# A change to a kernel

A Trainium2 kernel in raw Bass. Each change is traced through the code before it is run; then its result is given, and at the end why.

## The inputs

From the reference program:

~~~python
D_MODEL = 1024
BATCH = 1
SEQ = 512
DEPTH = 1
CTX_LEN = 256
GRID_W = 64
CHUNK = 64
EPS = 1e-6
GLA_HEADS = 4
GLA_DK = 64
GLA_DV = 128
GLA_INNER = GLA_HEADS * GLA_DV
GLA_RANK = 16
GLA_GATE_NORM = 16.0
SSD_HEADS = 8
SSD_P = 64
SSD_N = 64
SSD_GROUPS = 2
SSD_INNER = SSD_HEADS * SSD_P
SSD_CONV_DIM = SSD_INNER + 2 * SSD_GROUPS * SSD_N
CONV_K = 3
D_MIX = GLA_INNER + SSD_INNER
D_FF = -(-8 * D_MODEL // (3 * 256)) * 256
PROJ_SIZES = (GLA_HEADS * GLA_DK, GLA_HEADS * GLA_DK, GLA_INNER, GLA_INNER, 2 * GLA_RANK,
              SSD_INNER, SSD_CONV_DIM, 2 * SSD_HEADS)
D_IN_PROJ = sum(PROJ_SIZES)
PROJ_SPLITS = tuple(int(s) for s in np.cumsum(PROJ_SIZES)[:-1])
DEPTH_2 = 2
N_BRANCH = 4
BRANCH_WIDTH = 256
HEAD_DIM = 64
N_HEADS = BRANCH_WIDTH // HEAD_DIM
MLA_Q_RANK = 256
MLA_KV_RANK = 128
MLA_NOPE_DIM = 64
MLA_ROPE_DIM = 32
MLA_V_DIM = BRANCH_WIDTH // N_HEADS
ROPE_BASE = 10000.0
CONV_CH = BRANCH_WIDTH
CONV_WIDTH = 31
FORGET_BIAS_INIT = 3.0
TOP_K = 2
def setup_inputs(seed=0):
    out = dict(first_inputs(seed))
    for name, value in second_inputs(seed + 1).items():
        if name != "x":
            out[name + "_2"] = value
    return out
def setup_inputs(seed=0):
    import zlib
    import numpy as np
    out = dict(_drawn_inputs(seed))
    spreads = {}
    factors = {'conv_b': 4.02,
     'gla_bg_f': 2.769,
     'gla_bg_b': 2.969,
     'b_gate_2': 8.0,
     'b_forget_2': 56.232,
     'mla_q_norm_2': 8.0,
     'mla_kv_norm_2': 8.0,
     'conv_b_2': 6.546,
     'conv_ln_g_2': 7.291,
     'conv_ln_b_2': 8.0,
     'b_router_group_2': 4.623,
     'b_router_expert_2': 6.121}
    for name, (base, spread) in spreads.items():
        noise = np.random.default_rng([zlib.crc32(name.encode()), seed]).standard_normal(out[name].shape)
        drawn = base * np.exp(spread * noise) if base else spread * noise
        out[name] = jnp.asarray(drawn.astype(out[name].dtype))
    for name, factor in factors.items():
        out[name] = (out[name] * factor).astype(out[name].dtype)
    return out
~~~

## The kernel

This version passes the check below. Parts that the changes do not touch are left out, as marked.

~~~python
from contextlib import ExitStack, contextmanager
import numpy as np
import concourse.bass as bass
from concourse import mybir
F32 = mybir.dt.float32
F32R = mybir.dt.float32r
I32 = mybir.dt.int32
U32 = mybir.dt.uint32
ALU = mybir.AluOpType
ACT = mybir.ActivationFunctionType
AX = mybir.AxisListType
P = 128
D = 1024
KD = D // P
LAT, CTX = 512, 256
LT, CT = LAT // P, CTX // P
NT = LT + CT
HB = 512
EPS_A = 1e-6
GH, GK, GV = 4, 64, 128
GR = 16
# ... lines 22 to 26 left out
ROWS, GW = LAT // 64, 64
CONV_T = 6
C_Q, C_V, C_R, C_LR, C_Z, C_X, C_DT = 0, 512, 1024, 1536, 1568, 2080, 2848
# ... lines 30 to 49 left out
SLOTS = 4
# ... lines 51 to 53 left out
def build(nc, t):
    with ExitStack() as ctx:
# ... lines 56 to 61 left out
        def S(name):
            table = ring_sems if name in RING else layer_sems if inside["now"] else block_sems
            if name not in table:
                spare = [s for n, s in block_sems.items() if n not in taken] if table is layer_sems else []
                if spare:
                    n = next(n for n in block_sems if n not in taken)
                    taken.add(n)
                    table[name] = block_sems[n]
                else:
                    table[name] = ctx.enter_context(nc.semaphore(name if table is not layer_sems else "layer_" + name))
            return table[name]
# ... lines 73 to 79 left out
        ps = ctx.enter_context(nc.psum_tensor("banks", [P, 8, HB], F32))
# ... lines 81 to 89 left out
        ident_r = sb("ident", [P, P], F32R)
        ident = ident_r[:, :].bitcast(F32)
# ... lines 92 to 95 left out
        ones = sb("ones", [P, P])
# ... lines 97 to 100 left out
        one_c = sb("one_c", [P, 1])
# ... lines 102 to 124 left out
        def mm(out, pairs):
            pairs = list(pairs)
            for i, (l, r) in enumerate(pairs):
                last = nc.tensor.matmul(out, l, r, start=(i == 0), stop=(i == len(pairs) - 1))
            return last
# ... lines 130 to 137 left out
        def slot(n):
            return ring[n % SLOTS][:, :, :]
        def mm3(out, terms, start, stop):
            terms = list(terms)
            for i, (lh, ll, rh, rl) in enumerate(terms):
                nc.tensor.matmul(out, lh, rh, start=start and i == 0, stop=False)
                nc.tensor.matmul(out, lh, rl, start=False, stop=False)
                last = nc.tensor.matmul(out, ll, rh, start=False, stop=stop and i == len(terms) - 1)
            return last
# ... lines 147 to 154 left out
        def slot_lo(n):
            return ring_r[n % SLOTS][:, :, :]
        def split_hi(act, n, q, it, s):
# ... lines 158 to 160 left out
            nc.scalar.activation(hi_unit(s[1]), unit_of(ring, n, q), ACT.Copy).then_inc(S("unit_hi"), 1)
        def split_lo(dve, n, q, s):
            dve.wait_ge(S("unit_hi"), s[0] + 1)
            nc.vector.tensor_tensor(unit_of(ring_r, n, q), unit_of(ring, n, q), hi_unit(s[1]).bitcast(F32), ALU.subtract).then_inc(S("unit_lo"), 1)
# ... lines 165 to 167 left out
        def parts_lo(dve, name, hi, src, lo, at=0):
            for i, (h, x, l) in enumerate(zip(hi, src, lo)):
                dve.wait_ge(S(name + "_hi"), at + i + 1)
                nc.vector.tensor_tensor(l, x, h.bitcast(F32), ALU.subtract).then_inc(S(name + "_lo"), 1)
        def load(sp, n, it, halves):
            sp.wait_ge(S("chunk_free"), n + 1 + SLOTS * it)
            for dst, src in halves:
                sp.dma_start(dst, src).then_inc(S(f"chunk_in{n % SLOTS}"), 16)
        def landed(pe, n, it):
            pe.wait_ge(S(f"chunk_in{n % SLOTS}"), 32 * (n // SLOTS + 1) + 32 * it)
        def wsplit(n, src, width):
            v = src.rearrange("(k p) n -> p k n", p=P)
            s = slot(n)
            h = KD // 2
            return [(s[:, 0:h, 0:width], v[:, 0:h, :]), (s[:, h:KD, 0:width], v[:, h:KD, :])]
        def A(at, *shape):
            return cut(at, *shape)[0]
        def A_r(at, *shape):
            return cut(at, *shape, of=arena_r)[0]
# ... lines 187 to 189 left out
        post_diag = A(2048, 2 * KD, P)
        sq_junk = A(8192, D)
        mod_rows = A(9216, 2, HB)
        pair_sum = A(10240, 2)
        x_hat = A(14336, NT, D)
        x_ctx = A(20480, CT, D)
        mod_tmp = A(22528, P)
        gain_tmp = A(22656, P)
        convw_tmp = A(22784, P)
        c_silu = A(22928, KD, 2)
        qk = A(2048, NT, 512)
        v_gla = A(5120, NT, 512)
        r_silu = A(8192, LT, 512)
        z_silu = A(10240, LT, 512)
        g_log = A(12288, NT, 512)
        dt_sp = A(15360, NT, 16)
        dt_a = A(15456, NT, 16)
        a_neg = A(15552, 16)
# ... lines 208 to 214 stand in the diff
        sp_t2 = A(24212, 512)
        conv_lat = [A(23172, LAT)] + [img[:, k, :, :].rearrange("p a b -> p (a b)")[:, 0:LAT] for k in range(CONV_T - 1)]
        conv_ctx = [A(24724, CTX)] + [line[:, k, 0:CTX] for k in range(CONV_T - 1)]
        xbc = hT[:, 0:CONV_T, :]
        xb_tok = A(15616, NT, 640)
        y_gla = A(19456, LT, 512)
        g_half = A(21504, 256)
        g_dist = A(21760, 256)
        g_eq = A(22016, 256)
        g_ek = A(22272, 256)
        g_q = A(22528, 256)
# ... lines 226 to 232 left out
        def flat(mem, at, *shape):
            v = mem[:, at:at + int(np.prod(shape))]
            return v if len(shape) == 1 else v.rearrange("p (a b) -> p a b", a=shape[0])
        hT_end = hT[:, CONV_T:KD, :].rearrange("p k n -> p (k n)")
        hT_front = hT[:, 0:CONV_T, :].rearrange("p k n -> p (k n)")
        lent = ring[LENT % SLOTS][:, :, :].rearrange("p k n -> p (k n)")
# ... lines 239 to 268 left out
        convw_c = cols[:, 118:172]
        def consts_pool(pool):
            g = nc.gpsimd
            ident, causal = A(24000, P), A(24128, P)
# ... lines 273 to 301 left out
        def mod_act(act):
# ... lines 303 to 311 left out
            nc.scalar.activation(c_silu, ps[:, 5, 0:16].rearrange("p (r k) -> p k r", r=2), ACT.Silu).then_inc(S("cond_silu"), 1)
            nc.scalar.activation(c_parts[:, :, 0:2], ps[:, 5, 0:16].rearrange("p (r k) -> p k r", r=2), ACT.Silu).then_inc(S("cond_hi"), 1)
            for u in range(MOD_UNITS):
                landed(act, N_MOD + u, 0)
                for h in range(2):
                    if u:
                        act.wait_ge(S("mod_used"), 2 * (u - 1) + h + 1)
                    nc.scalar.activation(mod_hi[h], mod_half(ring, u, h), ACT.Copy).then_inc(S("mod_hi"), 1)
# ... lines 320 to 325 left out
                if u == 3 + NT:
                    nc.scalar.activation(stat[:, 8:8 + NT], stat[:, 0:NT], ACT.Sqrt, bias=eps_a[:, :], scale=1.0 / D).then_inc(S("pre_rms"), 1)
        def mod_pe(pe):
            pe.sem_inc(S("chunk_free"), SLOTS)
            pe.wait_ge(S("cond_in"), 48)
            nc.tensor.transpose(ps[:, 5, 0:64], mod_tmp[0:64, :], ident[0:64, 0:64]).then_inc(S("cond_acc"), 1)
# ... lines 332 to 356 left out
            nc.tensor.transpose(ps[:, 7, 64:118], convw_tmp[0:54, :], ident[0:54, 0:54]).then_inc(S("cols_acc"), 1)
        def mod_dve(dve):
# ... lines 359 to 362 left out
            V.tensor_tensor(c_parts[:, :, 2:4], c_silu, c_parts[:, :, 0:2].bitcast(F32), ALU.subtract).then_inc(S("cond_lo"), 1)
# ... lines 364 to 368 left out
            def low(u, h):
                dve.wait_ge(S("mod_hi"), 2 * u + h + 1)
                V.tensor_tensor(mod_half(ring_r, u, h), mod_half(ring, u, h), mod_hi[h].bitcast(F32), ALU.subtract).then_inc(S("mod_lo"), 1)
# ... lines 372 to 397 left out
            for r, chunk, g in ((0, 1, 0), (1, 1, 0), (0, 4, 8)):
                at = 48 * r + 8 * chunk
# ... lines 400 to 416 left out
        def rms_act(act, name, rows, junk):
# ... lines 418 to 421 left out
            nc.scalar.activation(stat[:, 8:8 + n], stat[:, 0:n], ACT.Sqrt, bias=eps_a[:, :], scale=1.0 / D).then_inc(S(name + "_rms"), 1)
        def rms_dve(dve, name, rows, dst, head, at, count):
# ... lines 424 to 429 left out
            for i, row in list(enumerate(rows))[at:at + count]:
                V.tensor_scalar(dst[:, i, :], row, stat[:, 16 + i:17 + i], None, ALU.mult).then_inc(S(name + "_hat"), 1)
        def turn_pe(pe, name, src, tiles, need, bank0=0, nk=KD, nb=2):
# ... lines 433 to 435 left out
            for k in range(nk):
                for t0 in range(0, tiles, 4):
                    if g >= nb:
                        pe.wait_ge(S(name + "_free"), g - nb + 1)
                    for i in range(t0, min(t0 + 4, tiles)):
                        last = nc.tensor.transpose(ps[:, bank0 + g % nb, (i - t0) * P:(i - t0 + 1) * P],
                                                   src[:, i, k * P:(k + 1) * P], ident[:, :])
                    last.then_inc(S(name + "_acc"), 1)
                    g += 1
        def turn_act(act, name, tiles, write, bank0=0, nk=KD):
# ... lines 446 to 452 left out
        def x_turn_pe(pe, name, need, i, bank):
            pe.wait_ge(S(need), i + 1)
            for k in range(KD):
                last = nc.tensor.transpose(ps[:, bank + k // 4, (k % 4) * P:(k % 4 + 1) * P], x_res[:, i, k * P:(k + 1) * P], ident[:, :])
            last.then_inc(S(name + "_acc"), 1)
        def x_turn_act(act, name, i, bank):
            act.wait_ge(S(name + "_acc"), i + 1)
            nc.scalar.activation(hT[:, :, tok_of(i)], ps[:, bank:bank + 2, :].rearrange("p a (b n) -> p (a b) n", n=P), ACT.Copy).then_inc(S(name + "_free"), 1)
        def modulated(chunk):
            def write(k, t0, w, src):
                r = 48 if t0 >= LT else 0
                return nc.scalar.activation(hT[:, k, t0 * P:t0 * P + w], src, ACT.Identity,
                                            scale=cols[:, r + 8 * (chunk + 1) + k:r + 8 * (chunk + 1) + k + 1],
                                            bias=cols[:, r + 8 * chunk + k:r + 8 * chunk + k + 1])
# ... lines 467 to 480 stand in the diff
            n = N_IN + 1
            load(sp, n, 0, [
                (slot(n)[:, :, 0:272], w[:, C_X + HB:C_DT + 16].rearrange("(k p) n -> p k n", p=P)),
                (slot(n)[:, :, 272:304], w[:, C_LR:C_LR + 32].rearrange("(k p) n -> p k n", p=P))])
# ... lines 485 to 559 stand in the diff
                A_(sp_t1[:, 0:96], dt_sp.rearrange("p a b -> p (a b)"), ACT.Abs)
                act.drain()
                A_(sp_t1[:, 0:96], sp_t1[:, 0:96], ACT.Exp, scale=-1.0)
# ... lines 563 to 604 stand in the diff
                        V.tensor_scalar(conv_ctx[k], src, wcol, None, ALU.mult)
# ... lines 606 to 615 stand in the diff
            dve.drain()
            V.tensor_scalar(sp_t2[:, 0:96], sp_t2[:, 0:96], -1.0, 1e-30, ALU.add, ALU.max)
            dve.drain()
            V.reciprocal(sp_t2[:, 0:96], sp_t2[:, 0:96])
            dve.drain()
            V.tensor_tensor(sp_t2[:, 0:96], sp_t2[:, 0:96], sp_t1[:, 0:96], ALU.mult)
            V.tensor_tensor(sp_t2[:, 96:192], sp_t1[:, 0:96], sp_t1[:, 0:96], ALU.mult)
            dve.drain()
            V.tensor_tensor(sp_t2[:, 0:96], sp_t2[:, 0:96], sp_t1[:, 96:192], ALU.mult)
            V.tensor_tensor(sp_t2[:, 96:192], sp_t1[:, 0:96], sp_t2[:, 96:192], ALU.subtract)
            dve.drain()
            V.tensor_tensor(sp_t2[:, 0:96], sp_t2[:, 0:96], sp_t2[:, 96:192], ALU.max)
            dve.drain()
            V.scalar_tensor_tensor(flat, flat, 0.0, sp_t2[:, 0:96], ALU.max, ALU.add)
            dve.drain()
            V.scalar_tensor_tensor(dt_a, dt_sp, -1.0, a_neg[:, None, :].to_broadcast([P, NT, 16]), ALU.mult, ALU.mult)
        SCAN = [(0, 4), (0, 5), (0, 0), (0, 1), (0, 2), (0, 3), (1, 5), (1, 4), (1, 3), (1, 2), (1, 1), (1, 0)]
        up_to = (u_le, u_ge)
        def ssd_prep_pe(pe):
            for i in range(NT):
# ... lines 636 to 638 left out
                for k in range(4):
                    nc.tensor.transpose(ps[:, b, k * P:(k + 1) * P], xbc[:, k, tok_of(i)], ident[:, :])
                nc.tensor.transpose(ps[:, b + 1, 0:P], xbc[:, 4, tok_of(i)], ident[:, :]).then_inc(S("xb_acc"), 1)
            pe.wait_ge(S("cz_full"), 1)
            for i in range(LT):
                if i >= 2:
                    pe.wait_ge(S("sc_free"), i - 1)
                for g in range(SG):
                    last = mm(ps[:, 4 + i % 2, g * P:(g + 1) * P], [(xbc[:, 4, tok_of(i)], s_cz[:, g, tok_of(i)])])
# ... lines 648 to 669 left out
        def scan_pe(pe):
            m = 0
            def sums(n):
# ... lines 673 to 681 left out
                mm(ps[:, 3, 8:16], [(ones[:, :], a)]).then_inc(S("ssd_cum"), 1)
# ... lines 683 to 690 left out
            for n, (d, i) in enumerate(SCAN):
                lat = i < LT
# ... lines 693 to 704 left out
                mm(ps[:, 6, :], [(xb_tok[:, i, 512:640], s_xw)]).then_inc(S("ssd_bx"), 1)
# ... lines 706 to 730 left out
        def scan_act(act):
# ... lines 732 to 735 left out
            for n, (d, i) in enumerate(SCAN):
                lat = i < LT
# ... lines 738 to 743 left out
                A_(g_ecol, ps[:, 7, 0:2], ACT.Exp, scale=0.5 / GATE_NORM).then_inc(S("gla_half"), 1)
# ... lines 745 to 750 left out
                A_(s_sm[:, 32:40], s_sm[:, 8:16], ACT.Exp).then_inc(S("ssd_small"), 1)
                act.wait_ge(S("gla_dist"), n + 1)
                A_(g_eq, g_dist, ACT.Exp, scale=1.0 / GATE_NORM)
                A_(g_ek, g_dist, ACT.Exp, scale=-1.0 / GATE_NORM).then_inc(S("gla_exp"), 1)
                act.wait_ge(S("ssd_wd"), n + 1)
                A_(s_sm[:, 24:32], s_sm[:, 24:32], ACT.Exp).then_inc(S("ssd_wexp"), 1)
                if lat:
                    act.wait_ge(S("ssd_seg"), m)
                    A_(s_l, ps[:, 4:6, :].rearrange("p a (h k) -> p (a h) k", k=P), ACT.Exp).then_inc(S("ssd_l"), 1)
# ... lines 760 to 770 left out
        def scan_dve(dve):
# ... lines 772 to 774 left out
            for n, (d, i) in enumerate(SCAN):
                lat = i < LT
# ... lines 777 to 794 left out
                V.tensor_tensor(g_dist, ps[:, 0, 0:256], g_half, ALU.subtract).then_inc(S("gla_dist"), 1)
# ... lines 796 to 798 left out
                V.tensor_tensor(s_sm[:, 24:32], s_sm[:, 8:16], s_sm[:, 0:8], ALU.subtract).then_inc(S("ssd_wd"), 1)
# ... lines 800 to 852 left out
        def merge_pool(pool):
            g = nc.gpsimd
            pool.wait_ge(S("merge_in"), 32)
            for i in range(LT):
                g.tensor_tensor(v3(r_silu[:, i, :], GV), v3(r_silu[:, i, :], GV), norm_rows[:, None, 0:128].to_broadcast([P, GH, GV]), ALU.mult).then_inc(S("merge_r"), 1)
        def merge_dve(dve):
# ... lines 859 to 861 left out
            def gated(i):
# ... lines 863 to 867 left out
                V.tensor_tensor(y, y, z_silu[:, i, :], ALU.mult).then_inc(S("merge_y"), 1)
            def scaled(i):
# ... lines 870 to 876 left out
                for g in range(SG):
                    at = slice(256 * g, 256 * (g + 1))
# ... lines 879 to 886 left out
        def merge_act(act):
            A_ = nc.scalar.activation
            def rooted(i):
# ... lines 890 to 896 left out
                A_(mstat[:, 28 + 6 * i:30 + 6 * i], mstat[:, 6 * i + 4:6 * i + 6], ACT.Sqrt, bias=eps_a[:, :], scale=1.0 / 256).then_inc(S("merge_rms"), 1)
# ... lines 898 to 904 left out
        def o_turned(act, i):
            for b in range(2):
                act.wait_ge(S("o_turn_acc"), 2 * i + b + 1)
                nc.scalar.activation(hT[:, 4 * b:4 * b + 4, tok_of(i)], ps[:, 2 * i + b, :].rearrange("p (k n) -> p k n", n=P), ACT.Copy).then_inc(S("o_turn_free"), 1)
# ... lines 909 to 913 left out
        def out_pe(pe):
# ... lines 915 to 920 left out
            def product(i):
                pe.wait_ge(S("o_turn_free"), 2 * i + 2)
                for j in range(2):
                    if i == 0:
                        landed(pe, N_OUT + j, 0)
                    mm(ps[:, 2 * i + j, :], [(hT[:, k, tok_of(i)], slot(N_OUT + j)[:, k, :]) for k in range(KD)]).then_inc(S("mix_acc"), 1)
# ... lines 927 to 942 left out
        def post_root(act, name, i):
            nc.scalar.activation(stat[:, 40 + i:41 + i], stat[:, 36 + i:37 + i], ACT.Identity, bias=eps_a[:, :], scale=1.0 / D)
            act.drain()
            nc.scalar.activation(stat[:, 8 + i:9 + i], stat[:, 32 + i:33 + i], ACT.Sqrt, bias=stat[:, 40 + i:41 + i], scale=1.0 / D).then_inc(S(name + "_rms"), 1)
# ... lines 947 to 955 left out
        def out_act(act):
            for i in range(LT):
# ... lines 958 to 966 left out
                nc.scalar.activation(stat[:, 20 + i:21 + i], stat[:, i:i + 1], ACT.Sqrt, bias=eps_a[:, :], scale=1.0 / D).then_inc(S("ffn_rms"), 1)
# ... lines 968 to 979 left out
        def up_sp(sp):
            for it, u in rounds(sp, UP, SLOTS):
                n = N_GU + u if not isinstance(it, int) else N_GU + it * SLOTS + u
                r = it if not isinstance(it, int) else 0
                at = bass.ds(it * (SLOTS * 256) + u * 256, 256)
# ... lines 985 to 988 left out
        def up_pe(pe):
            pe.wait_ge(S("ffn_turn_free"), KD)
            pe.sem_inc(S("unit_used"), 2)
            for it, u in rounds(pe, UP, SLOTS):
                n, r = up_chunk(it, u)
                for q in range(4):
                    pe.wait_ge(S("up_x_lo"), 2 * q + 2)
                    pe.wait_ge(S("unit_lo"), it * (4 * SLOTS) + 4 * u + q + 1)
                    for f in range(2):
                        b = 4 * (u % 2) + 2 * f
                        if q == 0:
                            pe.wait_ge(S("ffn_free"), it * (2 * SLOTS) + 2 * u + f + 1)
                        for m in range(2):
                            c0 = 256 * m + P * f
# ... lines 1003 to 1012 left out
        def up_act(act):
# ... lines 1014 to 1016 left out
            for it, u in rounds(act, UP, SLOTS):
# ... lines 1018 to 1022 left out
                for f in range(2):
# ... lines 1024 to 1026 left out
                    nc.scalar.activation(ffn_sil[:, f, :], ps[:, 4 * (u % 2) + 2 * f, :], ACT.Silu).then_inc(S("ffn_silu"), 1)
        def up_dve(dve):
# ... lines 1029 to 1032 left out
            for it, u in rounds(dve, UP, SLOTS):
# ... lines 1034 to 1038 left out
                for f in range(2):
                    g = it * (2 * SLOTS) + 2 * u + f
                    dve.wait_ge(S("ffn_silu"), g + 1)
                    dst = hid[:, bass.ds(g, 1), :].rearrange("p a b -> p (a b)") if not isinstance(it, int) else hid[:, g, :]
                    nc.vector.tensor_tensor(dst, ffn_sil[:, f, :], ps[:, 4 * (u % 2) + 2 * f + 1, :], ALU.mult).then_inc(S("ffn_free"), 1)
# ... lines 1044 to 1225 left out
        def yb_open_pool(pool):
            for c in range(2):
                nc.gpsimd.dma_start(y_rows[2 * LAT:2 * LAT + 1, 0:P], ident[0:1, :]).then_inc(S(f"yb_out{c}"), 16)
# ... lines 1229 to 1338 left out
        def mla_act(act, lay):
# ... lines 1340 to 1348 left out
            def latent(i):
                act.wait_ge(S("z0_turn_acc"), i + 1)
                for k in range(3):
                    dst = (cq_t[:, k, :] if k < 2 else ckv_t)[:, tok_of(i)]
# ... lines 1353 to 1581 left out
        def pj_act(act, R):
# ... lines 1583 to 1590 left out
            def done():
# ... lines 1592 to 1684 left out
        def conv_silu_act(act):
            act.wait_ge(S("glu_hat"), 1)
            for k in range(2):
                nc.scalar.activation(yT[:, 2, k, :], c_acc[:, k, :], ACT.Silu, scale=c2[:, 99 + k:100 + k],
                                     bias=c2[:, 101 + k:102 + k])
# ... lines 1690 to 1798 left out
        def gate_sp(sp, lay, R):
            w = at_layer("w_in_2", lay).rearrange("a (k p) n -> p (a k) n", p=P)
            for j in range(8):
                n, c0 = N_GT + j, 2468 + j * HB
                load(sp, n, R, [(slot(n)[:, 0:4, :], w[:, 0:4, c0:c0 + HB]), (slot(n)[:, 4:8, :], w[:, 4:8, c0:c0 + HB])])
            wo = at_layer("w_o_2", lay).rearrange("a (k p) n -> p (a k) n", p=P)
            for j in range(2):
                n, c0 = N_WO + j, j * HB
                load(sp, n, R, [(slot(n)[:, 0:4, :], wo[:, 0:4, c0:c0 + HB]), (slot(n)[:, 4:8, :], wo[:, 4:8, c0:c0 + HB])])
        def gate_pe(pe, R):
            for j in range(8):
                br, half = divmod(j, 2)
                n = N_GT + j
                for q in range(4):
# ... lines 1813 to 1815 left out
                    for d in range(4):
# ... lines 1817 to 1821 left out
                        if q == 3:
                            if d == 0:
                                pe.wait_ge(S("br_lo"), branch_at(j) + 1)
                            c0 = half * HB + d * P
# ... lines 1826 to 1911 left out
        def gate_dve(dve):
# ... lines 1913 to 1927 left out
            for j in range(8):
                gate_run(j, split, merged_part, branch_parts)
                for d in range(4):
                    g = 4 * j + d
                    dst = merged[:, 4 * (j % 2) + d, :]
# ... lines 1933 to 1994 left out
        def route_act(act, lay):
# ... lines 1996 to 2000 left out
            for i in range(LT):
# ... lines 2002 to 2004 left out
                act.dma_start(x_rows[i * P:(i + 1) * P, :], x_res[:, i, :]).then_inc(S("rows_out"), 16)
                act.wait_ge(S("m_turned"), i + 1)
                A_(hT[:, :, tok_of(i)], ps[:, 2 * (i % 2):2 * (i % 2) + 2, :].rearrange("p a (b n) -> p (a b) n", n=P), ACT.Copy).then_inc(S("m_copied"), 1)
# ... lines 2008 to 2012 left out
            A_(gex, gex, ACT.Exp).then_inc(S("lg_exp"), 1)
            act.wait_ge(S("e_diff"), 1)
            A_(e_w[:, 1, :], e_w[:, 1, :], ACT.Exp).then_inc(S("e_exp"), 1)
        def route_pe(pe):
# ... lines 2017 to 2024 left out
            def logits(i):
# ... lines 2026 to 2028 left out
                mm(ps[0:36, 6 + i % 2, 0:P], [(w_rt[:, k, :], hT[:, k, tok_of(i)]) for k in range(KD)]).then_inc(S("lg_tok"), 1)
# ... lines 2030 to 2054 left out
            mm(ps[0:CAP, 6, 0:XBLK], [(pl_oh[:, j, :], bl_oh[:, j, :]) for j in range(2 * LT)]).then_inc(S("tab_acc"), 1)
        def route_dve(dve):
# ... lines 2057 to 2075 left out
            V.tensor_tensor(gex, lg[:, :, 0:4], gmx[:, :, 0:1].to_broadcast([P, LT, 4]), ALU.subtract).then_inc(S("lg_shift"), 1)
# ... lines 2077 to 2094 left out
            V.tensor_tensor(e_w[:, 1, :], emx[:, :, 1], emx[:, :, 0], ALU.subtract).then_inc(S("e_diff"), 1)
# ... lines 2096 to 2179 left out
        def route_pool(pool):
# ... lines 2181 to 2184 left out
            pool.wait_ge(S("rows_out"), LT * 16)
# ... lines 2186 to 2202 left out
        def experts_sp(sp, lay, R):
# ... lines 2204 to 2217 left out
            with sp.If(n_over > 0):
                sp.wait_ge(S("chunk_free"), N_B + B_CHUNKS + SLOTS + SLOTS * R)
                sp.sem_inc(S("ov_dn"), 1)
                with sp.Fori(0, OVER, 1) as k:
                    e = lay * NE + sp.value_load(ove_i[0:1, bass.ds(k, 1)], min_val=0, max_val=NE - 1)
                    sp.wait_ge(S("ov_dn"), k + 1)
                    for dst, src in gu_halves(0, w[0][bass.ds(e, 1)], w[1][bass.ds(e, 1)]) + dn_halves(1, w[2][bass.ds(e, 1)]):
                        sp.dma_start(dst, src).then_inc(S("ov_w"), 16)
# ... lines 2226 to 2239 left out
        def experts_pe(pe, lay, R):
# ... lines 2241 to 2251 left out
            def rows_out(c, n, hi=dn_hi, bank=4):
                w = dn_rows(ring_r, n)
                for h in range(2):
                    at = slice(h * HB, (h + 1) * HB)
                    last = mm3(ps[0:CAP, bank + h, :], [(ht_hi[:, c, f, :], ht_lo[:, c, f, :], hi[:, f, at], w[:, f, at]) for f in range(2)], True, True)
                return last
# ... lines 2258 to 2270 left out
            def down(b, c, n):
# ... lines 2272 to 2274 left out
                rows_out(c, ex_down(n)).then_inc(S("ex_dn"), 1)
# ... lines 2276 to 2286 left out
            def last():
# ... lines 2288 to 2293 left out
                rows_out(1, ex_down(b), dn_hi_last, 0).then_inc(S("ex_dn"), 1)
                pe.drain().then_inc(S("chunk_free"), 1)
            def overflow_pe():
                with overflows(pe):
                    pe.wait_ge(S("ex_yb"), NE + 1)
                    with pe.Fori(0, OVER, 1) as k:
# ... lines 2300 to 2311 left out
                        rows_out(0, 1).then_inc(S("ov_dn"), 1)
# ... lines 2313 to 2333 left out
        def experts_act(act, lay, R):
# ... lines 2335 to 2365 left out
            def rows(b, c, bank=4):
                act.wait_ge(S("ex_dn"), b + 1)
                act.wait_ge(S(f"yb_out{c}"), yb_done(b, c, lay))
                copy_rows(c, bank).then_inc(S("ex_yb"), 1)
# ... lines 2370 to 2564 left out
        def _(sp):
# ... lines 2566 to 2576 left out
        def _(pe):
# ... lines 2578 to 2597 left out
            with in_layer("pe"), pe.Fori(0, LAYERS, 1) as lay:
# ... lines 2599 to 2601 left out
                soft_pe(pe, "mla", lambda h, i: mq_t[0:MD, h, tok_of(i)], lambda h, w: mk_t[0:MD, h, 0:w], v_mla, mla_p, mla_pt)
# ... lines 2603 to 2607 left out
                soft_pe(pe, "fox", lambda h, i: f_q[:, h, tok_of(i)], lambda h, w: f_k[:, h // 2, 0:w], f_v, fox_p, fox_pt, f_row)
                rendezvous(pe, "pe")
                gate_pe(pe, R)
                route_pe(pe)
                rendezvous(pe, "pe")
                experts_pe(pe, lay, R)
                rendezvous(pe, "pe")
                set_back(pe, "pe", lay + 1)
        @block.scalar
        def _(act):
            rendezvous(act, "act")
            rope_act(act)
# ... lines 2620 to 2625 stand in the diff
            ssd_prep_act(act)
            rendezvous(act, "act")
            scan_act(act)
            rendezvous(act, "act")
            merge_act(act)
            out_act(act)
            turn_act(act, "ffn_turn", LT, modulated(3))
            rendezvous(act, "act")
            up_act(act)
            rendezvous(act, "act")
# ... lines 2636 to 2651 left out
                gate_act(act, lay, R)
                route_act(act, lay)
                rendezvous(act, "act")
                experts_act(act, lay, R)
                ln2_act(act)
                rendezvous(act, "act")
                set_back(act, "act", lay + 1)
            act.wait_ge(S("out_done"), 1 + 16 * LT * LAYERS)
        @block.vector
        def _(dve):
            rendezvous(dve, "dve")
# ... lines 2663 to 2668 stand in the diff
            ssd_prep_dve(dve)
            rendezvous(dve, "dve")
            scan_dve(dve)
            rendezvous(dve, "dve")
            merge_dve(dve)
            out_dve(dve)
            rendezvous(dve, "dve")
            up_dve(dve)
            rendezvous(dve, "dve")
            down_dve(dve)
            rendezvous(dve, "dve")
# ... lines 2680 to 2699 left out
        def _(pool):
# ... lines 2701 to 2751 left out
~~~

## The check

Each version is built for the chip and then run in the instruction-level simulator with its race detector on. The run must end, and the outputs must be finite and agree with the reference within bounds. A version can fail by a data race, a semaphore race, a deadlock, NaN or inf, wrong values, a read of memory that it has not written, or a refusal by the build. The simulator fills memory that was never written with NaN and refuses most reads of bytes that still belong to an earlier tile.

## Change 1, to the kernel above

~~~diff
--- before.py
+++ after.py
@@ -208,7 +208,7 @@
         d_skip = A(15568, SH)
         img = A(15616, CONV_T, ROWS + 2, GW + 2)
         line = A(15616 + 3960, CONV_T, CTX + 2)
-        lr_t = A(15616 + 3960 + 1548, 2, LAT + CTX)
+        lr_t = A(15616 + 3960 + 1548, LAT + CTX)
         gate_w = A(22660, 2, 256)
         dt_b = A(24980, 16)
         sp_t1 = A(23700, 512)
@@ -467,14 +467,45 @@
             return write
         pre_rows = [x_res[:, i, :] for i in range(LT)] + [x_ctx[:, i, :] for i in range(CT)]
         N_IN = 12
-        row_jobs = ([(2, i, 256 if i >= LT else 0, 256 if i >= LT else 512) for i in range(NT)]
-                    + [(3, i, 0, 512) for i in range(NT)] + [(4, i, 0, 512) for i in range(LT)]
-                    + [(5, i, 0, 512) for i in range(LT)])
-        col_jobs = [(0, k) for k in range(4)] + [(1, k) for k in range(2)]
+        row_tiles = {2: [(i, 256 if i >= LT else 0) for i in range(NT)], 3: [(i, 0) for i in range(NT)],
+                     4: [(i, 0) for i in range(LT)], 5: [(i, 0) for i in range(LT)]}
+        col_tiles = {0: [(k * P, P) for k in range(4)], 1: [(0, P), (P, P), (2 * P - 16, 64)]}
         tok_of = lambda i: slice(i * P, (i + 1) * P)
         strips = ((0, LAT), (LAT, CTX))
-        def logit_at(r):
-            return r // 2 if r % 2 and r // 2 < NT else None
+        xh_lat = [A_r(10240 + LAT * k, LAT) for k in range(4)] + [A_r(LAT * k, LAT) for k in range(4)]
+        xh_ctx = [A_r(8192 + CTX * k, CTX) for k in range(KD)]
+        xh = [[xh_lat[k], xh_ctx[k]] for k in range(KD)]
+        dt_t = A(23700, LAT + CTX)[0:2 * GR]
+        LOGIT_AT = 8
+        def wu_hi(u):
+            return A_r((6144 if u < 16 else 21124) + 2 * HB * (u % 2), 2, HB)
+        def wu_width(u):
+            return 304 if u // 4 == 1 else HB
+        def wu_of(chunks, u):
+            return chunks[(N_IN + u // 4) % SLOTS][:, 2 * (u % 4):2 * (u % 4) + 2, 0:wu_width(u)]
+        def x_token(k, i):
+            return xh_lat[k][:, tok_of(i)] if i < LT else xh_ctx[k][:, tok_of(i - LT)]
+        def proj_hi_act(act, u):
+            if u % 4 == 0:
+                landed(act, N_IN + u // 4, 0)
+            if u >= 2:
+                act.wait_ge(S("proj_used"), u - 1)
+            if u == 16:
+                act.wait_ge(S("logit_acc"), NT)
+            nc.scalar.activation(wu_hi(u)[:, :, 0:wu_width(u)], wu_of(ring, u), ACT.Copy).then_inc(S("proj_hi"), 1)
+        def proj_lo_dve(dve, u):
+            dve.wait_ge(S("proj_hi"), u + 1)
+            nc.vector.tensor_tensor(wu_of(ring_r, u), wu_of(ring, u), wu_hi(u)[:, :, 0:wu_width(u)].bitcast(F32), ALU.subtract).then_inc(S("proj_lo"), 1)
+        def x_parts_dve(dve):
+            V = nc.vector
+            for k in range(KD):
+                dve.wait_ge(S("pre_turn_free"), 2 * k + 2)
+                for h, (s0, sw) in zip(xh[k], strips):
+                    V.tensor_copy(h, hT[:, k, s0:s0 + sw])
+                dve.drain()
+                for h, (s0, sw) in zip(xh[k], strips):
+                    last = V.tensor_tensor(hT_r[:, k, s0:s0 + sw], hT[:, k, s0:s0 + sw], h.bitcast(F32), ALU.subtract)
+                last.then_inc(S("proj_x"), 1)
         def proj_sp(sp):
             w = t["w_in"][0]
             load(sp, N_IN, 0, wsplit(N_IN, w[:, C_X:C_X + HB], HB))
@@ -485,75 +516,68 @@
             for j, c0 in enumerate((C_Q, C_V, C_R, C_Z)):
                 load(sp, n + 1 + j, 0, wsplit(n + 1 + j, w[:, c0:c0 + HB], HB))
         def proj_pe(pe):
-            g, chunk = 0, 0
-            def bank():
-                if g >= 4:
-                    pe.wait_ge(S("proj_free"), g - 3)
-                return g % 4
-            def next_chunk(c):
-                nonlocal chunk
-                if c != chunk:
+            def unit_done(u):
+                if u % 4 == 3 and u < 20:
                     pe.drain().then_inc(S("chunk_free"), 1)
-                    landed(pe, N_IN + c, 0)
-                    chunk = c
-            landed(pe, N_IN, 0)
-            for c, k0 in col_jobs:
-                next_chunk(c)
-                for s0, sw in strips:
-                    mm(ps[:, bank(), 0:sw], [(slot(N_IN + c)[:, k, k0 * P:(k0 + 1) * P], hT[:, k, s0:s0 + sw]) for k in range(KD)]).then_inc(S("proj_acc"), 1)
-                    g += 1
-            w = slot(N_IN + 1)
-            for d in range(2):
-                for s0, sw in strips:
-                    mm(ps[0:GR, bank(), 0:sw], [(w[:, k, 272 + GR * d:272 + GR * (d + 1)], hT[:, k, s0:s0 + sw]) for k in range(KD)]).then_inc(S("proj_acc"), 1)
-                    g += 1
-            pe.wait_ge(S("gate_in"), 8 * 16)
-            for i in range(NT):
-                mm(ps[:, bank(), 0:16], [(hT[:, k, tok_of(i)], w[:, k, 256:272]) for k in range(KD)]
-                   + [(ones[0:1, :], dt_b[0:1, :])]).then_inc(S("proj_acc"), 1)
-                g += 1
-            gate_inputs = g
-            for r, (c, i, c0, wd) in enumerate(row_jobs):
-                next_chunk(c)
-                mm(ps[:, bank(), 0:wd], [(hT[:, k, tok_of(i)], slot(N_IN + c)[:, k, c0:c0 + wd]) for k in range(KD)]).then_inc(S("proj_acc"), 1)
-                g += 1
-                j = logit_at(r)
-                if j is None:
-                    continue
-                if j == 0:
-                    pe.wait_ge(S("proj_free"), gate_inputs)
+            def small_step():
+                pe.wait_ge(S("gate_in"), 8 * 16)
+                pe.wait_ge(S("proj_free"), 14)
+                for i in range(NT):
+                    last = mm(ps[:, 7, 16 * i:16 * (i + 1)], [(dt_t[:, tok_of(i)], ident[0:2 * GR, GR:2 * GR]), (ones[0:1, :], dt_b[0:1, :])])
+                last.then_inc(S("proj_acc"), 1)
+            def logit(j):
+                if j == 1:
+                    pe.wait_ge(S("proj_free"), 15)
                 if j >= 2:
                     pe.wait_ge(S("logit_free"), j - 1)
                 for d in range(2):
-                    last = mm(ps[:, 4 + j % 2, 256 * d:256 * (d + 1)],
-                              [(lr_t[0:GR + 1, d, tok_of(j)], gate_w[0:GR + 1, d, :])])
+                    last = mm(ps[:, 6 + j % 2, 256 * d:256 * (d + 1)], [(lr_t[0:2 * GR + 1, tok_of(j)], gate_w[0:2 * GR + 1, d, :])])
                 last.then_inc(S("logit_acc"), 1)
+            for u in range(8):
+                c, q = divmod(u, 4)
+                pe.wait_ge(S("proj_lo"), u + 1)
+                if c == 0:
+                    pe.wait_ge(S("proj_x"), 2 * q + 2)
+                for m, (c0, w) in enumerate(col_tiles[c]):
+                    for n, (s0, sw) in enumerate(strips):
+                        if c == 1 and q == 0:
+                            pe.wait_ge(S("proj_free"), 2 * m + n + 1)
+                        last = mm3(ps[0:w, m + 4 * n, 0:sw],
+                                   [(wu_hi(u)[:, e, c0:c0 + w], slot_lo(N_IN + c)[:, 2 * q + e, c0:c0 + w], xh[2 * q + e][n], hT_r[:, 2 * q + e, s0:s0 + sw])
+                                    for e in range(2)], q == 0, q == 3)
+                        if q == 3:
+                            last.then_inc(S("proj_acc"), 1)
+                pe.drain().then_inc(S("proj_used"), 1)
+                unit_done(u)
+            for u in range(8, 24):
+                c, q = divmod(u, 4)
+                pe.wait_ge(S("proj_lo"), u + 1)
+                for i, c0 in row_tiles[c]:
+                    if q == 0:
+                        if c == 5 and i == 0:
+                            pe.wait_ge(S("logit_free"), NT)
+                        pe.wait_ge(S("proj_free"), {2: 14, 3: 15 + i + 1, 4: 21 + i + 1, 5: 27}[c])
+                    last = mm3(ps[:, i + (LT if c == 5 else 0), 0:HB - c0],
+                               [(x_token(2 * q + e, i), hT_r[:, 2 * q + e, tok_of(i)], wu_hi(u)[:, e, c0:HB], slot_lo(N_IN + c)[:, 2 * q + e, c0:HB])
+                                for e in range(2)], q == 0, q == 3)
+                    if q == 3:
+                        last.then_inc(S("proj_acc"), 1)
+                pe.drain().then_inc(S("proj_used"), 1)
+                unit_done(u)
+                if u == 8:
+                    small_step()
+                if 0 <= u - LOGIT_AT < NT:
+                    logit(u - LOGIT_AT)
         def proj_act(act):
             A_ = nc.scalar.activation
+            act.wait_ge(S("img_zero"), 1)
             for d, n in enumerate(("f", "b")):
-                act.dma_start(gate_w[0:GR, d, :], t["gla_wg_" + n][0]).then_inc(S("gate_in"), 16)
-                act.dma_start(gate_w[GR:GR + 1, d, :], t["gla_bg_" + n]).then_inc(S("gate_in"), 16)
+                act.dma_start(gate_w[GR * d:GR * (d + 1), d, :], t["gla_wg_" + n][0]).then_inc(S("gate_in"), 16)
+                act.dma_start(gate_w[2 * GR:2 * GR + 1, d, :], t["gla_bg_" + n]).then_inc(S("gate_in"), 16)
                 act.dma_start(dt_b[0:1, SH * d:SH * (d + 1)], t["dt_bias_" + n]).then_inc(S("gate_in"), 16)
                 act.dma_start(a_neg[:, SH * d:SH * (d + 1)], t["a_log_" + n].broadcast_to([P, SH])).then_inc(S("gate_in"), 16)
             act.dma_start(d_skip, t["d_skip"].broadcast_to([P, SH])).then_inc(S("skip_in"), 16)
-            g = 0
             nc.scalar.preload_act_table_set(EXP_LN)
-            act.wait_ge(S("img_zero"), 1)
-            def copy(dst, src, f=ACT.Copy):
-                nonlocal g
-                act.wait_ge(S("proj_acc"), g + 1)
-                A_(dst, src(ps[:, g % 4, :]), f).then_inc(S("proj_free"), 1)
-                g += 1
-            for k in range(CONV_T):
-                copy(img[:, k, 1:ROWS + 1, 1:GW + 1], lambda b: b.rearrange("p (a b) -> p a b", b=GW))
-                copy(line[:, k, 1:CTX + 1], lambda b: b[:, 0:CTX])
-            act.drain().then_inc(S("img_full"), 1)
-            for d in range(2):
-                for s0, sw in strips:
-                    copy(lr_t[0:GR, d, s0:s0 + sw], lambda b: b[0:GR, 0:sw])
-            for i in range(NT):
-                copy(dt_sp[:, i, :], lambda b: b[:, 0:16])
-            dsts = {2: qk, 3: v_gla, 4: r_silu, 5: z_silu}
             def dt_logs():
                 act.wait_ge(S("gate_in"), 8 * 16)
                 act.drain()
@@ -563,42 +587,83 @@
                 A_(a_neg, a_neg, ACT.Exp)
                 act.drain()
                 A_(sp_t1[:, 96:192], sp_t1[:, 0:96], ACT.Ln, bias=one_c[:, :]).then_inc(S("dt_log"), 1)
-            for r, (c, i, c0, w) in enumerate(row_jobs):
-                if r == 2 * NT:
-                    dt_logs()
-                copy(dsts[c][:, i, c0:c0 + w], lambda b: b[:, 0:w], ACT.Silu if c in (4, 5) else ACT.Copy)
-                j = logit_at(r)
-                if j is not None:
-                    act.wait_ge(S("logit_acc"), j + 1)
-                    if j:
-                        act.wait_ge(S("logit_free"), j)
-                    A_(sp_t1, ps[:, 4 + j % 2, :], ACT.Abs)
-                    act.drain()
-                    A_(sp_t1, sp_t1, ACT.Exp, scale=-1.0)
-                    act.drain()
-                    A_(sp_t2, sp_t1, ACT.Ln, bias=one_c[:, :]).then_inc(S("logit_log"), 1)
+            def logit_logs(j):
+                act.wait_ge(S("logit_acc"), j + 1)
+                if j:
+                    act.wait_ge(S("logit_free"), j)
+                A_(sp_t1, ps[:, 6 + j % 2, :], ACT.Abs)
+                act.drain()
+                A_(sp_t1, sp_t1, ACT.Exp, scale=-1.0)
+                act.drain()
+                A_(sp_t2, sp_t1, ACT.Ln, bias=one_c[:, :]).then_inc(S("logit_log"), 1)
+            def images(k, at):
+                act.wait_ge(S("proj_acc"), at + 1)
+                A_(img[:, k, 1:ROWS + 1, 1:GW + 1], ps[:, k % 4, :].rearrange("p (a b) -> p a b", b=GW), ACT.Copy).then_inc(S("proj_free"), 1)
+                act.wait_ge(S("proj_acc"), at + 2)
+                A_(line[:, k, 1:CTX + 1], ps[:, 4 + k % 4, 0:CTX], ACT.Copy).then_inc(S("proj_free"), 1)
+                act.drain().then_inc(S("img_full"), 1)
+            def rows_out(c, at, bank, f=ACT.Copy):
+                dst = {2: qk, 3: v_gla, 4: r_silu, 5: z_silu}[c]
+                for n, (i, c0) in enumerate(row_tiles[c]):
+                    act.wait_ge(S("proj_acc"), at + (len(row_tiles[c]) if c == 5 or i >= LT else n + 1))
+                    A_(dst[:, i, c0:HB], ps[:, bank + i, 0:HB - c0], f).then_inc(S("proj_free"), 1)
+            def hi(*units):
+                for u in units:
+                    proj_hi_act(act, u)
+            hi(1, 2, 3, 4)
+            for k in range(4):
+                images(k, 2 * k)
+            hi(5, 6, 7, 8)
+            for k in (4, 5):
+                images(k, 2 * k)
+            for n, (s0, sw) in enumerate(strips):
+                act.wait_ge(S("proj_acc"), 12 + n + 1)
+                A_(dt_t[:, s0:s0 + sw], ps[0:2 * GR, 2 + 4 * n, 0:sw], ACT.Copy)
+                A_(lr_t[0:2 * GR, s0:s0 + sw], ps[2 * GR:4 * GR, 2 + 4 * n, 0:sw], ACT.Copy).then_inc(S("proj_free"), 1)
+            hi(9)
+            act.wait_ge(S("proj_acc"), 15)
+            A_(dt_sp.rearrange("p a b -> p (a b)"), ps[:, 7, 0:16 * NT], ACT.Copy).then_inc(S("proj_free"), 1)
+            for j in range(3):
+                hi(10 + j)
+                logit_logs(j)
+            rows_out(2, 15, 0)
+            for j in range(3):
+                hi(13 + j)
+                logit_logs(3 + j)
+            hi(16)
+            rows_out(3, 21, 0)
+            dt_logs()
+            hi(17, 18, 19, 20)
+            rows_out(4, 27, 0, ACT.Silu)
+            hi(21, 22, 23)
+            rows_out(5, 31, LT, ACT.Silu)
             for k in range(CONV_T):
                 act.wait_ge(S("conv_acc"), k + 1)
                 A_(xbc[:, k, 0:LAT], conv_lat[k], ACT.Silu, bias=gains_c[:, 16 + k:17 + k])
                 A_(xbc[:, k, LAT:LAT + CTX], conv_ctx[k], ACT.Silu, bias=gains_c[:, 16 + k:17 + k])
         def proj_pool(pool):
             nc.gpsimd.memset(img, 0.0)
-            nc.gpsimd.memset(lr_t[0:GR + 1, :, :], 1.0)
+            nc.gpsimd.memset(lr_t[0:2 * GR + 1, :], 1.0)
+            nc.gpsimd.memset(gate_w[0:2 * GR + 1, :, :], 0.0)
             nc.gpsimd.memset(line, 0.0).then_inc(S("img_zero"), 1)
         def proj_dve(dve):
             V = nc.vector
-            dve.wait_ge(S("img_full"), 1)
-            for k in range(CONV_T):
-                lat = conv_lat[k].rearrange("p (a b) -> p a b", b=GW)
-                for n, (dy, dx) in enumerate((dy, dx) for dy in range(3) for dx in range(3)):
-                    wcol = convw_c[:, 6 * (3 * dy + dx) + k:6 * (3 * dy + dx) + k + 1]
+            def conv_step(n):
+                k, n = divmod(n, 12)
+                if n == 0:
+                    dve.wait_ge(S("img_full"), k + 1)
+                if n < 9:
+                    dy, dx = divmod(n, 3)
+                    lat = conv_lat[k].rearrange("p (a b) -> p a b", b=GW)
+                    wcol = convw_c[:, 6 * n + k:6 * n + k + 1]
                     src = img[:, k, dy:dy + ROWS, dx:dx + GW]
                     if n == 0:
                         V.tensor_scalar(lat, src, wcol, None, ALU.mult)
                     else:
                         V.scalar_tensor_tensor(lat, src, wcol, lat, ALU.mult, ALU.add)
                     dve.drain()
-                for dx in range(3):
+                else:
+                    dx = n - 9
                     wcol = convw_c[:, 6 * (3 + dx) + k:6 * (3 + dx) + k + 1]
                     src = line[:, k, dx:dx + CTX]
                     if dx == 0:
@@ -606,10 +671,27 @@
                     else:
                         V.scalar_tensor_tensor(conv_ctx[k], src, wcol, conv_ctx[k], ALU.mult, ALU.add)
                     done = dve.drain()
-                done.then_inc(S("conv_acc"), 1)
-                dve.wait_ge(S("logit_log"), k + 1)
-                V.scalar_tensor_tensor(g_log[:, k, :], ps[:, 4 + k % 2, :], 0.0, sp_t2, ALU.min, ALU.subtract).then_inc(S("logit_free"), 1)
+                    if dx == 2:
+                        done.then_inc(S("conv_acc"), 1)
+            def logit_out(j):
+                dve.wait_ge(S("logit_log"), j + 1)
+                V.scalar_tensor_tensor(g_log[:, j, :], ps[:, 6 + j % 2, :], 0.0, sp_t2, ALU.min, ALU.subtract).then_inc(S("logit_free"), 1)
+            def dt_steps():
+                proj_dt_dve(dve)
+            step = 0
+            for u in range(1, 24):
+                proj_lo_dve(dve, u)
+                if 10 <= u < 10 + NT:
+                    logit_out(u - 10)
+                if u == 19:
+                    dt_steps()
+                for _ in range(CONV_STEPS[u]):
+                    conv_step(step)
+                    step += 1
             dve.drain()
+        CONV_STEPS = [0] * 5 + [4] * 4 + [4] * 4 + [5] * 4 + [4] * 4 + [2, 1, 1]
+        def proj_dt_dve(dve):
+            V = nc.vector
             flat = dt_sp.rearrange("p a b -> p (a b)")
             dve.wait_ge(S("dt_log"), 1)
             V.tensor_scalar(sp_t2[:, 0:96], sp_t1[:, 0:96], 1.0, None, ALU.add)
@@ -2620,6 +2702,7 @@
             mod_act(act)
             rendezvous(act, "act")
             turn_act(act, "pre_turn", NT, modulated(0))
+            proj_hi_act(act, 0)
             rendezvous(act, "act")
             proj_act(act)
             rendezvous(act, "act")
@@ -2663,6 +2746,8 @@
             rope_dve(dve)
             mod_dve(dve)
             rendezvous(dve, "dve")
+            x_parts_dve(dve)
+            proj_lo_dve(dve, 0)
             rendezvous(dve, "dve")
             proj_dve(dve)
             rendezvous(dve, "dve")
~~~

### Trace

**1. Hunks.**
- `lr_t` shrinks to [768], words 21124–21892.
- New tables and views: `xh_lat`, `xh_ctx`, `dt_t` (23700–24468), `wu_hi`. New helpers use `proj_hi`, `proj_lo`, `proj_used`, `proj_x`.
- `proj_pe`: 24 units of `mm3`, banks 0–7; logits move to banks 6/7; `small_step` writes bank 7.
- `proj_act`: new `gate_w` rows, new copy order; `img_zero` wait moved first.
- `proj_pool`: new memsets.
- `proj_dve`: convolution interleaved with `proj_lo_dve`; dt steps moved to u=19.
- Main blocks: unit 0 and `x_parts_dve` run before the rendezvous.

**2. Count constants.** `proj_acc`: chunk 0 gives 1–8, chunk 1 gives 9–14, `small_step` 15, chunk 2 16–21, chunk 3 22–27, chunk 4 28–31, chunk 5 32–35. ScalarE waits at offsets 12, 15, 15, 21, 27, 31, which match. `proj_free`: images 1–12, strips 13–14, `dt_sp` 15, then 16–21, 22–27, 28–31, 32–35. `CONV_STEPS` has 24 entries and sums to 16+16+20+16+4 = 72 = 6×12. `chunk_free` rises at u=3,7,11,15,19, five times, as the removed `next_chunk` did. The counts agree.

**3. PSUM bank reuse.**
- Chunk 1 tile (m,n) uses bank m+4n and waits `proj_free` ≥ 2m+n+1, the copy of that bank.
- Chunk 2 waits 14. Chunk 3 tile i waits 16+i, chunk 4 tile i waits 22+i.
- Chunk 5 uses banks 4–7: 27 covers banks 4 and 5, `logit_free` ≥ 6 covers 6 and 7.
- `logit(0)` writes bank 6 after `proj_free` ≥ 14. `logit(1)` writes bank 7 after 15, the `dt_sp` copy. Later ones wait `logit_free` ≥ j−1.
- In `logit_logs`/`logit_out`, VectorE reads the bank only after `logit_log`.
No bank is shared unordered.

**4. Deadlock?** u=4 needs `proj_free` 1–6; ScalarE runs `hi(1..4)` then images 0–3. u=8 needs `proj_lo` 9 (VectorE u=8, after conv steps 0–11, needing `img_full` ≥ 1) and `proj_free` 14. VectorE u=10 waits `logit_log` 1, which follows `logit(0)` after unit 8. `hi(16)` needs `proj_used` 15 (unit 14) and `logit_acc` 6 (after unit 13). `rows_out(3)` needs unit 15, whose `proj_lo` 16 comes at VectorE u=15. VectorE u=19 waits `dt_log`, raised before `hi(17)`. Conv channel 5 starts at step 60, long after `img_full` 6. `chunk_in` for chunk 4 needs the free given at u=3. No cycle appears.

**5. `wu_hi` buffers.** For u<16 they span 6144–8192, inside `v_gla` (5120–8192). `rows_out(3)` writes `v_gla` tiles 2–5 there. Tile n waits `proj_acc` 22+n, raised inside unit 15, which reads buffer 1 (7168–8192). Tiles 0–3 cover 5120–7168: buffer 0, last read by unit 14 and by `proj_lo` 15, both behind `proj_used` 15 in `hi(16)`. Tiles 4 and 5 wait 27, the last matmul of unit 15. The Trainium skill, page "TensorE: Matmul & The Clock Gate", states that matmuls complete in program order, so 27 covers all of unit 15. Closed by `if c == 5 or i >= LT`.

For u≥16 they span 21124–23172, over `lr_t` and `gate_w` (22660–23172). Buffer 0 waits `logit_acc` ≥ 6 at u=16; buffer 1 follows in `hi(17)` behind that wait. `convw_c` lives in `cols`, outside this range.

**6. `xh` buffers.** `xh_ctx` spans 8192–10240, equal to `r_silu`. `rows_out(4)` writes it after unit 19; `xh_ctx` was last read in unit 15. `xh_lat[0..3]` spans 10240–12288, equal to `z_silu`, written after `proj_acc` 35, the last matmul. `xh_lat[4..7]` spans 0–2048, below `qk`; what else lives there is left out. In the turn phase these ranges avoid `x_hat` (14336–20480); `sq_junk`, `mod_rows` and `pair_sum` belong to the phase before the rendezvous. Unit 0's write at 6144–7168 overlaps no printed live buffer. `x_parts_dve` waits 2k+2, matching two groups per k in `turn_pe`.

**7. `hT` against `xbc`.** The final Silu writes `xbc` after `rows_out(5)` waited 35, so every PE read of `hT_r` is done. The definition of `hT_r` is left out.

**8. Values of chunk 1, tile (240, 64).** Columns 240–255 are x columns, 256–271 dt, 272–303 low-rank. PSUM rows 16–31 hold dt. `ident[0:32, 16:32]` selects them, multiplying rows 0–15 (finite) by zero. Rows 32–63 go to `lr_t[0:32]`; row 32 stays 1.0. `gate_w[:, d]` holds weights in rows 16d..16d+15, the bias in row 32, zeros elsewhere. The product equals the old one. The copy reads from partition 32 and writes at partition 0, both quadrant starts. Both matmul operands start at partition 0.

**9. `dt_t` against its neighbours.** `dt_t` covers `sp_t1` (23700–24212) and `sp_t2[0:256]`. It is written after `proj_acc` 13–14 and read by `small_step`. `logit_logs(0)` writes `sp_t1` after the wait for `proj_acc` 15. `conv_lat[0]` (23172–23684) and `conv_ctx[0]` (24724–24980) lie outside. Ordered.

**10. `dt_logs` against `logit_out(5)`.** `dt_logs` writes only `sp_t1`; VectorE's `logit_out(5)` reads `sp_t2` and PSUM. It reads `dt_sp` after `act.drain()`. `logit_logs(5)`'s Ln read of `sp_t1` precedes that drain too. On VectorE, `proj_dt_dve` writes `sp_t2[0:96]` at u=19; `logit_out(5)` read it at u=15, with drained conv steps between. `logit_logs(j)` rewrites `sp_t1`/`sp_t2` after `logit_free` ≥ j. Closed.

**11. Pool memsets against the gate DMAs.** `gate_w` is now zeroed by GpSimd and then written by ScalarE-issued DMAs. The only link is `img_zero`, raised by the last memset, on `line`. The Trainium skill, page "GPSIMD Engine Reference", says an instruction completes when all eight cores are done and each core works through instructions in turn on its own partitions. The `line` memset spans all 128 partitions, so each core has passed its `gate_w` share first. `act.wait_ge(S("img_zero"), 1)` now stands before the DMAs. The `lr_t` memset against ScalarE's copy rests on the same line.

**12. Same-engine neighbours.** `x_parts_dve` drains between copy and subtract; the next k touches other bytes. Conv step writes into `img[k−1]` and `line[k−1]` follow drains. Only the `lr_t` copy raises `proj_free` for a strip; the `dt_t` copy precedes it on the same queue with no increment of its own. The Trainium skill, page "PSUM — Partial Sum Buffer", calls the ScalarE queue strict FIFO, with updates firing at completion; both copies are the same size and path. `small_step` writes six groups in bank 7, each closed before the next start clears bits, so the data stays. In `mm3`, each bank holds one group with `start` at q=0 only.

**13. Operand legality.** The float32r writes come from ScalarE copies and VectorE subtracts into `A_r`, `ring_r`, `hT_r` views. A VectorE `tensor_copy` into float32r is new; the Trainium skill does not say how it is checked. Moving widths are 512 or 256, outputs within one bank.

**14. Forecast.** Counts, bank reuse and aliasing all close on printed lines, and no certain fault was found. The riskiest accesses are the `gate_w` DMAs over the memset, closed by the `img_zero` wait, and `v_gla` tiles 4–5 over `wu_hi`, closed by the wait for 27. The `dt_t` copy with no increment and the unseen 0–2048 range remain possible faults. A pass is expected.

Verdict before the run: it passes the check (chance of passing: 62 in 100).

### Result

The version passed the check.

## Why change 1 passed

A near version read memory that it had not written, or went out of bounds:

~~~text
RuntimeError: Attempt to read data for sbuf tensor ring1 (id: 10) accessed memory that's potentially conflicting with
  - ring1_parts (line 83, 
~~~

From that version to this one:

~~~diff
--- before.py
+++ after.py
@@ -470,5 +470,5 @@
         row_tiles = {2: [(i, 256 if i >= LT else 0) for i in range(NT)], 3: [(i, 0) for i in range(NT)],
                      4: [(i, 0) for i in range(LT)], 5: [(i, 0) for i in range(LT)]}
-        col_tiles = {0: [(k * P, P) for k in range(4)], 1: [(0, P), (P, P), (2 * P, 64)]}
+        col_tiles = {0: [(k * P, P) for k in range(4)], 1: [(0, P), (P, P), (2 * P - 16, 64)]}
         tok_of = lambda i: slice(i * P, (i + 1) * P)
         strips = ((0, LAT), (LAT, CTX))
@@ -476,10 +476,10 @@
         xh_ctx = [A_r(8192 + CTX * k, CTX) for k in range(KD)]
         xh = [[xh_lat[k], xh_ctx[k]] for k in range(KD)]
-        dt_t = A(23700, LAT + CTX)[0:16]
+        dt_t = A(23700, LAT + CTX)[0:2 * GR]
         LOGIT_AT = 8
         def wu_hi(u):
             return A_r((6144 if u < 16 else 21124) + 2 * HB * (u % 2), 2, HB)
         def wu_width(u):
-            return 320 if u // 4 == 1 else HB
+            return 304 if u // 4 == 1 else HB
         def wu_of(chunks, u):
             return chunks[(N_IN + u // 4) % SLOTS][:, 2 * (u % 4):2 * (u % 4) + 2, 0:wu_width(u)]
@@ -513,5 +513,5 @@
             load(sp, n, 0, [
                 (slot(n)[:, :, 0:272], w[:, C_X + HB:C_DT + 16].rearrange("(k p) n -> p k n", p=P)),
-                (slot(n)[:, :, 288:320], w[:, C_LR:C_LR + 32].rearrange("(k p) n -> p k n", p=P))])
+                (slot(n)[:, :, 272:304], w[:, C_LR:C_LR + 32].rearrange("(k p) n -> p k n", p=P))])
             for j, c0 in enumerate((C_Q, C_V, C_R, C_Z)):
                 load(sp, n + 1 + j, 0, wsplit(n + 1 + j, w[:, c0:c0 + HB], HB))
@@ -524,5 +524,5 @@
                 pe.wait_ge(S("proj_free"), 14)
                 for i in range(NT):
-                    last = mm(ps[:, 7, 16 * i:16 * (i + 1)], [(dt_t[:, tok_of(i)], ident[0:16, 0:16]), (ones[0:1, :], dt_b[0:1, :])])
+                    last = mm(ps[:, 7, 16 * i:16 * (i + 1)], [(dt_t[:, tok_of(i)], ident[0:2 * GR, GR:2 * GR]), (ones[0:1, :], dt_b[0:1, :])])
                 last.then_inc(S("proj_acc"), 1)
             def logit(j):
@@ -619,5 +619,5 @@
             for n, (s0, sw) in enumerate(strips):
                 act.wait_ge(S("proj_acc"), 12 + n + 1)
-                A_(dt_t[:, s0:s0 + sw], ps[0:16, 2 + 4 * n, 0:sw], ACT.Copy)
+                A_(dt_t[:, s0:s0 + sw], ps[0:2 * GR, 2 + 4 * n, 0:sw], ACT.Copy)
                 A_(lr_t[0:2 * GR, s0:s0 + sw], ps[2 * GR:4 * GR, 2 + 4 * n, 0:sw], ACT.Copy).then_inc(S("proj_free"), 1)
             hi(9)
~~~

The easiest break is the new split of the chunk in `slot(N_IN + 1)`. `wu_of` takes columns `0:wu_width(u)` of the ring slot, and `proj_hi_act` reads all of them for units 4–7. The two DMAs of `proj_sp` write `0:272` and `272:304`, with no gap, and `return 304 if u // 4 == 1 else HB` stops the read at their end. The tile `(2 * P - 16, 64)` spans columns 240–303, inside the same range, and still puts the low-rank rows at PSUM partitions 32–63.

The near version loaded `0:272` and `288:320` but read `0:320`, so columns 272–287 were never loaded for this chunk. The message names a read of `ring1` conflicting with `ring1_parts`; with `N_IN = 12`, 13 % 4 = 1 picks that slot. The reader is likely the ScalarE copy of unit 4, and `ring1_parts` is likely `ring_r`; the message names neither, and line 83 is left out.

The deciding rule comes from the check and the message: most reads of bytes that still belong to an earlier tile are refused, and this one was. On the chip (not run), those 16 columns would feed PSUM rows 16–31, which the near version never copied out.

The trace in hindsight. No single step decided it: steps 2–6 closed counts, banks and aliasing, and their numbers recount correctly. Step 8 checked columns 240–303 for values, but no step set `wu_width` 304 against the loaded `0:272` and `272:304`, the place where the near version broke.

Step 4 is true but incomplete in "u=4 needs `proj_free` 1–6": it also waits `proj_lo` ≥ 5, which needs `hi(4)` and the landed chunk 13; no cycle follows.

Step 10 is false in "`dt_logs` writes only `sp_t1`": its line `A_(a_neg, a_neg, ACT.Exp)` also writes `a_neg`, which `logit_out(5)` does not touch, so the step's conclusion stands. Step 13 is false in "Moving widths are 512 or 256": `small_step` moves `ident[0:2 * GR, GR:2 * GR]`, which is 16 wide. Step 6 is loose in "after unit 19": the first copies of `rows_out(4)` wait for `proj_acc` 28 and up, raised inside unit 19, and they are safe because `xh_ctx` was last read in unit 15.

Steps 6 and 7 rested on left-out lines (words 0–2048, `hT_r`); step 12 guessed from "the same size and path". The run settles, for the check only, the `dt_t` copy without an increment, the 0–2048 range, the `gate_w` memset order and the float32r `tensor_copy`.

To carry over. When a change adds a pass that reads a whole column range of a reused ring slot, set that width against the union of the column ranges that the slot's DMAs write, and look for gaps.
